# A change to a kernel

A Trainium2 kernel in raw Bass. Each change is traced through the code before it is run; then its result is given, and at the end why.

## The inputs

From the reference program:

~~~python
D_MODEL = 1024
BATCH = 1
SEQ = 1024
DEPTH = 2
DEC_BATCH = 8
DEC_SEQ = 1
PAST_LEN = 8192
PAGE_SIZE = 128
N_MIXERS = 2
N_S5_LAYERS = (DEPTH + 1) // 2
N_CONV_LAYERS = DEPTH // 2
S5_WIDTH = D_MODEL
S5_GROUP_CH = 16
S5_GROUPS = S5_WIDTH // S5_GROUP_CH
S5_STATE = 64
D_CONV = D_MODEL
CONV_W = 3
D_FF = 2816
ALPHA = (2.0 * DEPTH) ** 0.25
BETA = (8.0 * DEPTH) ** -0.25
LN_EPS = 1e-5
kernel_name = "hybrid_s5_shortconv_convffn_decode_step"
~~~

The reference program's inputs, by name, type and shape:

~~~text
x_prompt: float32 [1, 1024, 1024]
x_sample: float32 [8, 1, 1024]
c_prompt: float32 [1, 1024]
c_sample: float32 [8, 1024]
state_s5_re: float32 [1, 8, 64, 64]
state_s5_im: float32 [1, 8, 64, 64]
state_conv: float32 [1, 8, 2, 1024]
state_ffn: float32 [2, 8, 2, 5632]
w_ada: float32 [1024, 12288]
b_ada: float32 [12288]
s5_w_in: float32 [1, 1024, 1024]
s5_lam_re: float32 [1, 64, 64]
s5_lam_im: float32 [1, 64, 64]
s5_log_dt: float32 [1, 64]
s5_b_re: float32 [1, 64, 64, 16]
s5_b_im: float32 [1, 64, 64, 16]
s5_c_re: float32 [1, 64, 16, 64]
s5_c_im: float32 [1, 64, 16, 64]
s5_d: float32 [1, 1024]
s5_w_glu: float32 [1, 1024, 2048]
sc_w_in: float32 [1, 1024, 3072]
sc_conv_w: float32 [1, 3, 1024]
sc_w_out: float32 [1, 1024, 1024]
ffn_w_up: float32 [2, 1024, 5632]
ffn_conv_w: float32 [2, 3, 5632]
ffn_conv_b: float32 [2, 5632]
ffn_w_down: float32 [2, 2816, 1024]
ln_g: float32 [2, 2, 1024]
ln_b: float32 [2, 2, 1024]
~~~

## The kernel

This version passes the check below. Parts that the changes do not touch are left out, as marked.

~~~python
import math
from contextlib import ExitStack
import numpy as np
import concourse.bass as bass
from concourse import mybir
F32 = mybir.dt.float32
F32R = mybir.dt.float32r
I32 = mybir.dt.int32
ALU = mybir.AluOpType
ACT = mybir.ActivationFunctionType
D = 1024
KC = 8
SEQ = 1024
NS = 8
NT = SEQ + NS
TH = NT // 3
# ... lines 17 to 42 left out
NU = U_S5 + U_GLU + 2 * (FC * 2 + FC) + 8 * 3 + 8
UP_GLU = U_S5
UP_F0 = UP_GLU + U_GLU
UP_SC = UP_F0 + 2 * FC
UP_F1 = UP_SC + 24
N_GLU = U_S5
N_F0 = N_GLU + U_GLU
N_SC = N_F0 + 3 * FC
N_F1 = N_SC + 32
# ... lines 52 to 57 stand in the diff
KPH = 9
def bc(ap, shape):
    return ap.to_broadcast(shape)
def trunk_kernel(nc, xT, cT, wada, bada, wstream, lam, bT, cS, dT, h0T, ident, stack, eye16, pmask, lnp,
                 cwf, cwc, stf, stc, yT, sfin, ssm, fb, fs1, cb, cs1):
    ctx = ExitStack()
    with ctx:
        def sem(name):
            return ctx.enter_context(nc.semaphore(name))
        def sb(name, shape, dt=F32, stack=ctx):
            return stack.enter_context(nc.sbuf_tensor(name, shape, dt))
        pack_dram = nc.dram_tensor("s5_pack", (KC, 128, PK), F32, kind="Internal").ap()
        k0_dram = nc.dram_tensor("s5_k0", (KC, 128, 128), F32, kind="Internal").ap()
        HH = sb("HH", [128, KC, NT], F32R)
# ... lines 72 to 74 left out
        HL = sb("HL", [128, KC, NT], F32R)
        RAW = sb("RAW", [128, 2, 1024])
        ew = ExitStack()
        AW = sb("AW", [128, 8, 1024], F32, ew)
        ew.close()
        WH = sb("WH", [128, 4, 1024], F32R)
        WL = sb("WL", [128, 4, 1024], F32R)
# ... lines 82 to 84 left out
        ZERO = sb("ZERO", [128, 1])
        EPST = sb("EPST", [128, 1])
        LNP = sb("LNP", [128, 4, 2, KC])
        LC = sb("LC", [128, 4, KC])
        CWC = sb("CWC", [128, KC, 3])
        STC = sb("STC", [128, KC, 2, NS])
        CB = sb("CB", [128, KC, 10])
        early = ExitStack()
        ADA = sb("ADA", [128, 2, 2, 1024], F32, early)
# ... lines 94 to 101 stand in the diff
        H0 = sb("H0", [128, 2, NP_, NS], F32, early)
        SSM = H0
        SFIN = sb("SFIN", [128, 2, NP_], F32, early)
        DSK = sb("DSK", [128, KC], F32, early)
        E16 = sb("E16", [128, GC], F32, early)
        PM = sb("PM", [128, 4, NS], F32, early)
        PKA = sb("PKA", [128, PK], F32, early)
        PKB = PKA
        ea = ExitStack()
# ... lines 111 to 123 left out
        FIRST = [ADA[:, 0], ADA[:, 1], AW[:, 2:4], AW[:, 6:8], UALL[:, 0:2, 0:1024], UALL[:, 2:4, 0:1024],
# ... lines 125 to 143 left out
        early.close()
# ... lines 145 to 168 left out
        FB4 = [((0, 1, 0), (3, 4, 1), (2, 7, 3), (5, 6, 4))] + [((0, 2, 0), (3, 5, 2), (1, 7, 3), (4, 6, 5))] * 2
        FREE4 = (1, 2, 4, 5)
# ... lines 171 to 175 left out
        BK = [ctx.enter_context(nc.psum_tensor(f"bank{i}", [128, 512], F32)) for i in range(8)]
# ... lines 177 to 185 left out
        s_fev = sem("first_ada_partial_taken")
        s_ftr = sem("first_ada_pair_summed")
        s_fmod = sem("first_modulations_taken")
        s_b1 = sem("scale_biases_ready")
# ... lines 190 to 196 left out
        s_asum = sem("ada_pair_summed")
# ... lines 198 to 200 left out
        s_unit = sem("unit_split")
        s_up = sem("up_bank_done")
        s_ev = sem("up_bank_taken")
        s_down = sem("down_bank_done")
        s_dev = sem("down_bank_taken")
        s_low = sem("first_low_half_ready")
        s_h = sem("h_ready")
# ... lines 208 to 255 left out
        s_xr = sem("residual_ready")
# ... lines 257 to 263 left out
        s_xn = sem("half_normalized")
        s_smp = sem("sample_h_ready")
        s_hhi = sem("half_h_hi_ready")
# ... lines 267 to 276 left out
        def _(sp):
            sp.dma_start(SC[:, :, :], cT).then_inc(s_c, 16)
            for dst, src in ((LAM[:, :, :], lam), (BADA[:, :], bada), (IDN[:, :], ident), (STK[:, :], stack)):
                sp.dma_start(dst, src).then_inc(s_cst, 16)
            for p in range(4):
                for f, u in ((2 * p, 2 * p), (2 * p + 1, 8 + 2 * p)):
                    sp.dma_start(FIRST[f], wada[u:u + 2, :, :].rearrange("a p n -> p a n")).then_inc(s_first[f], 16)
# ... lines 284 to 296 left out
            for a in range(2):
                sp.dma_start(ADA[:, a], wada[ADA0 + 2 * a:ADA0 + 2 * a + 2, :, :].rearrange("a p n -> p a n"))\
                    .then_inc(s_adain[a], 16)
            def load_unit(n, slot, at=0):
                sp.wait_ge(s_unit, n - 1)
                sp.dma_start(RAW[:, slot, :], wstream[bass.ds(n + at, 1), :, :].rearrange("a p n -> p (a n)"))\
                    .then_inc(s_raw[slot], 16)
            def load_phase(n0, order, groups):
# ... lines 305 to 308 left out
                ups(n0)
                with sp.Fori(0, groups - 1) as a:
                    ups(n0 + up_n + (up_n + 2) * a)
                    for q in range(2):
                        load_unit(n0 + 2 * up_n + (up_n + 2) * a + q, q)
                for q in range(2):
                    load_unit(n0 + up_n + (up_n + 2) * (groups - 1) + q, q)
# ... lines 316 to 356 left out
            sp.wait_ge(s_unit, U_S5 + 1)
# ... lines 358 to 406 left out
        def _(pool):
# ... lines 408 to 411 left out
            def split_unit(n, slot):
                pool.wait_ge(s_raw[slot % 2], 8 * (n - slot % 2) + 16)
                pool.tensor_tensor(WH[:, slot, :], RAW[:, slot % 2, :], bc(ZERO[:, :], [128, 1024]), ALU.add).then_inc(s_hi, 1)
                pool.wait_ge(s_hi, n + 1)
                pool.tensor_tensor(WL[:, slot, :], RAW[:, slot % 2, :], WH[:, slot, :].bitcast(F32), ALU.subtract)\
                    .then_inc(s_unit, 1)
            def low_unit(n, slot):
                pool.wait_ge(s_raw[slot % 2], 8 * (n - slot % 2) + 16)
                pool.wait_ge(s_hi, n + 1)
                pool.tensor_tensor(WL[:, slot, :], RAW[:, slot % 2, :], WH[:, slot, :].bitcast(F32), ALU.subtract)\
                    .then_inc(s_unit, 1)
            def samples(p):
# ... lines 424 to 434 left out
                pool.tensor_tensor(HH[:, ks, SEQ:NT], hs, bc(ZERO[:, :].unsqueeze(2), [128, 2, NS]), ALU.add)
                pool.drain()
                pool.tensor_tensor(HL[:, ks, SEQ:NT], hs, HH[:, ks, SEQ:NT].bitcast(F32), ALU.subtract).then_inc(s_xsmp, 1)
# ... lines 438 to 488 left out
            with pool.Fori(0, 3) as a:
                for b in range(4):
                    pool.wait_ge(s_up, 3 * (4 * a + b) + 3 * 9)
                    split_unit(12 + 4 * a + b, b)
            def users():
                out = [(s_up, 3 * (n + 1)) for n in range(N_F0 - 4)]
                out += [(s_up, 3 * (N_F0 - 4) + 9 + i) for i in range(4)]
                def phase(up, dn, groups, ups):
                    seq, u, g = [], up, 0
                    def ups_(k):
                        nonlocal u
                        for _ in range(k):
                            u += 1
                            seq.append((s_up, 3 * u))
                    ups_(ups)
                    seq[0:4] = [(s_up, 3 * up + 9 + i) for i in range(4)]
# ... lines 505 to 509 left out
                out += phase(UP_F0, D_F0, FC // 2, 4)
# ... lines 511 to 519 left out
            def looped(lo, count):
                with pool.Fori(0, count) as a:
                    for q in range(12):
                        s, v = used[lo + q - 4]
                        step = 24 if s is s_up else 48
# ... lines 525 to 527 left out
            def residual(li, t):
                pool.wait_ge(s_h, 3 * li + max(t, 1) + 1)
# ... lines 530 to 534 left out
            def layer_norm(li, n):
                straight(n, n + 2)
                if li:
                    pool.wait_ge(s_hhi, 6 * li + 1)
                    pool.tensor_tensor(HL[:, 0:4, 0:TH], HF[:, 0:4, 0:TH], HH[:, 0:4, 0:TH].bitcast(F32), ALU.subtract)\
                        .then_inc(s_low, 1)
                    pool.wait_ge(s_xr, li + 1)
# ... lines 542 to 552 left out
            layer_norm(2, N_F1)
            straight(N_F1 + 6, N_F1 + 12)
            looped(N_F1 + 12, 4)
            straight(N_F1 + 60, NU)
            for t, lo, hi in ((1, 0, 4), (1, 4, KC), (2, 3, 4)):
                pool.wait_ge(s_xn, 18 + 2 * t + hi // KC + 1)
                for k in range(lo, hi):
                    xk = X[:, k, TH * t:TH * (t + 1)]
                    pool.tensor_scalar(xk, xk, LC[:, 2, k:k + 1], LC[:, 3, k:k + 1], ALU.mult, ALU.add).then_inc(s_y4, 1)
        @block.tensor
# ... lines 563 to 580 stand in the diff
                    wh = WH[:, slot, 128 * k:128 * (k + 1)]
                    wl = WL[:, slot, 128 * k:128 * (k + 1)]
                    hh, hl = HH[:, k, TH * t:TH * (t + 1)], HL[:, k, TH * t:TH * (t + 1)]
                    pe.matmul(o, wh, hh, start=k == 0, stop=False)
                    pe.matmul(o, wh, hl, start=False, stop=False)
                    m = pe.matmul(o, wl, hh, start=False, stop=k == KC - 1)
                return m
            def up_unit(n, slot, u):
                pe.wait_ge(s_unit, n + 1)
                for t in range(3):
                    pe.wait_ge(s_ev, 3 * u + t - 5)
                    up_half(slot, t, 0)
                    up_half(slot, t, 4).then_inc(s_up, 1)
            def first_partial(f):
# ... lines 595 to 613 stand in the diff
                    pe.wait_ge(s_unit, n + 1)
                    for t in range(3):
                        if t == 2:
                            pe.wait_ge(s_xsmp, p + 1)
                        m = up_half(n, t, 2 * p, 2 * p + 2)
                        if p == 3:
                            m.then_inc(s_up, 1)
            pe.wait_ge(s_silu, 2)
            for p in range(4):
                first_partial(2 * p)
# ... lines 624 to 629 stand in the diff
                    first_u(p - 2)
            first_u(2)
            first_u(3)
            pe.wait_ge(s_ones, 1)
            def s5_input(j):
                pe.wait_ge(s_w, j + 1)
                for pl in range(2):
                    for q in range(4):
                        m = pe.transpose(BK[6 + pl][:, 128 * q:128 * (q + 1)],
# ... lines 639 to 671 left out
            def first_glu(t, lo, hi):
                pe.wait_ge(s_unit, N_GLU + 1)
                pe.wait_ge(s_rot, KC)
                pe.wait_ge(s_hl, KC - 1)
                for i in range(lo, hi):
                    k = S_ORD[i]
                    wh, wl = WH[:, 0, 128 * k:128 * (k + 1)], WL[:, 0, 128 * k:128 * (k + 1)]
                    hh, hl = HH[:, k, TH * t:TH * (t + 1)], HL[:, k, TH * t:TH * (t + 1)]
                    pe.matmul(BK[t][:, 0:TH], wh, hh, start=i == 0, stop=False)
                    pe.matmul(BK[t][:, 0:TH], wh, hl, start=False, stop=False)
                    m = pe.matmul(BK[t][:, 0:TH], wl, hh, start=False, stop=i == KC - 1)
                return m
            def pair(a):
                if a:
# ... lines 686 to 692 stand in the diff
                for k in range(k0, k1):
                    wh = WH[:, n % 2, 128 * k:128 * (k + 1)]
                    wl = WL[:, n % 2, 128 * k:128 * (k + 1)]
                    hh, hl = HH[:, k, TH * t:TH * (t + 1)], HL[:, k, TH * t:TH * (t + 1)]
                    pe.matmul(o, wh, hh, start=k == 0, stop=False)
                    pe.matmul(o, wh, hl, start=False, stop=False)
                    last = pe.matmul(o, wl, hh, start=False, stop=k == KC - 1)
                return last
            pe.wait_ge(s_ev, 6)
            a = m = 0
            for n in range(KC):
# ... lines 704 to 708 left out
                for i in range(U_STEP[n]):
# ... lines 710 to 718 left out
                    pe.wait_ge(s_unit, 2 + m // 3 + 1)
                    if m > 3:
                        pe.wait_ge(s_ev, 6 + U_FREE[m])
                    third_of_u(m, 0, 4)
                    pair(a)
                    third_of_u(m, 4, 8).then_inc(s_up, 1)
# ... lines 725 to 734 left out
            def chunk_inputs(j):
# ... lines 736 to 741 left out
                for q in range(4):
                    for pl in range(2):
                        for g2 in range(2):
                            at = PK_WT + 512 * pl + 128 * q + 64 * g2
                            m = pe.matmul(BK[pl][64 * g2:64 * (g2 + 1), 128 * q:128 * (q + 1)], PKB[:, at:at + 64],
                                          UTS[min(j, 1)][:, 2 * q + g2, :], start=q == 0, stop=True, skip_group_check=True)
                m.then_inc(s_e, 1)
            def toeplitz(j):
# ... lines 750 to 752 left out
                for q in range(4):
                    for g2 in range(2):
                        m = pe.matmul(BK[2 + g2][:, 128 * q:128 * (q + 1)], UTS[min(j, 1)][:, 2 * q + g2, :], TT[:, 2 * q + g2, :],
                                      start=q == 0, stop=False, skip_group_check=True)
# ... lines 757 to 767 left out
            def outputs(j):
# ... lines 769 to 777 left out
                for q in range(4):
                    for pl in range(2):
                        for g2 in range(2):
                            rows = slice(64 * g2, 64 * (g2 + 1))
                            at = PK_CA + 576 * pl + 144 * q + 16
                            m = pe.matmul(BK[2 + g2][:, 128 * q:128 * (q + 1)], GS[rows, pl, q, 0:NCH],
                                          PKB[rows, at:at + 128], start=False, stop=True, skip_group_check=True)
# ... lines 785 to 798 left out
            pe.wait_ge(s_ev, 3 * U_S5)
            chunk_inputs(0)
            pe.wait_ge(s_mod, a)
            to_tokens(1)
            to_chunks(1)
            pe.wait_ge(s_kr, KC)
            pe.wait_ge(s_bdtev, KC)
            sample_inputs(0)
            for j in range(KC):
                n = G_SCAN[j] if j < KC - 1 else 0
                if j + 1 < KC:
# ... lines 810 to 816 stand in the diff
                    ada_sum(a, BK[7][:, 256:274])
                if j == 0:
                    toeplitz(0)
                outputs(j)
                if j == KC - 1:
                    first_glu(0, 0, 3)
                if j + 2 < KC:
# ... lines 824 to 830 stand in the diff
                    ada_sum(a + 1, BK[7][:, 256:274])
                if j + 1 < KC:
                    sample_inputs(j + 1)
                back(j)
                a += n
            first_glu(0, 3, KC - 1)
            first_glu(1, 0, KC - 1)
            pe.wait_ge(s_hl, KC)
            first_glu(0, KC - 1, KC).then_inc(s_up, 1)
            first_glu(1, KC - 1, KC).then_inc(s_up, 1)
            pe.wait_ge(s_yt, 2 * KC)
            first_glu(2, 0, KC).then_inc(s_up, 1)
            for i in range(1, U_GLU - 4):
                up_unit(N_GLU + i, i % 4, UP_GLU + i)
            def third(o, slot, t, between=None):
                for k in range(KC):
                    if between and k in between:
                        between[k]()
                    wh = WH[:, slot, 128 * k:128 * (k + 1)]
                    wl = WL[:, slot, 128 * k:128 * (k + 1)]
                    hh, hl = HH[:, k, TH * t:TH * (t + 1)], HL[:, k, TH * t:TH * (t + 1)]
                    pe.matmul(o, wh, hh, start=k == 0, stop=False)
                    pe.matmul(o, wh, hl, start=False, stop=False)
                    m = pe.matmul(o, wl, hh, start=False, stop=k == KC - 1)
                return m
            def down_item(out, slot, g0, t, o):
                for q in range(2):
                    sl = (slot + q) % 4
                    wh, wl = WH[:, sl, 128 * o:128 * (o + 1)], WL[:, sl, 128 * o:128 * (o + 1)]
                    gh, gl = GH[:, g0 + q, TH * t:TH * (t + 1)], GL[:, g0 + q, TH * t:TH * (t + 1)]
                    pe.matmul(out, wh, gh, start=q == 0, stop=False)
                    pe.matmul(out, wh, gl, start=False, stop=False)
                    m = pe.matmul(out, wl, gh, start=False, stop=q == 1)
                m.then_inc(s_down, 1)
            def down_pair(n, slot, d, chunks_ready, g0):
                pe.wait_ge(s_unit, n + 2)
                pe.wait_ge(s_g2, chunks_ready)
                for i in range(3 * KC):
                    pe.wait_ge(s_dev, d + i + 1)
                    down_item(BK[6 + i % 2][:, 0:TH], slot, g0, i // KC, i % KC)
            def part_count(li, t, var):
                return 2 * (3 * li + t) + var + 1
            def mean_part(li, t):
                if li == 0:
                    pe.wait_ge(s_row, 8 + 2 * t)
                elif t < 2:
                    pe.wait_ge(s_dev, LD_[li] + (32 if t and li == 3 else 16 * t + 24) + 2)
                else:
                    pe.wait_ge(s_xr, li + 1)
                for k in (0, 2, 4, 6, 1, 3, 5, 7):
                    g = k // 2
                    m = pe.matmul(BK[VB[li][t]][32 * g:32 * (g + 1), 0:TH], ONES[:, 0:32], X[:, k, TH * t:TH * (t + 1)],
                                  start=k % 2 == 0, stop=k % 2 == 1, skip_group_check=True)
                m.then_inc(s_part, 1)
            def mean_sum(li, t):
                pe.wait_ge(s_pev, part_count(li, t, 0))
                pe.matmul(BK[MB[li][t]][:, 0:TH], ONES[:, :], PS[:, 0, :], start=True, stop=True).then_inc(s_mean, 1)
            def variance_part(li, t):
                pe.wait_ge(s_cent, 2 * (3 * li + t) + 2)
                for h in range(2):
                    pe.wait_ge(s_sq, 2 * (3 * li + t) + h + 1)
                    for k in (4 * h, 4 * h + 2, 4 * h + 1, 4 * h + 3):
                        g = k // 2
                        m = pe.matmul(BK[MB[li][t]][32 * g:32 * (g + 1), 0:TH], ONES[:, 0:32], SQS[li][:, k, :],
                                      start=k % 2 == 0, stop=k % 2 == 1, skip_group_check=True)
                m.then_inc(s_part, 1)
            def variance_sum(li, t):
                pe.wait_ge(s_pev, part_count(li, t, 1))
                pe.matmul(BK[VB[li][t]][:, 0:TH], ONES[:, :], PS[:, 1, :], start=True, stop=True).then_inc(s_var, 1)
            def last_glu(t, lo, hi, between=None):
                ev = 3 * (UP_GLU + 12)
                for i in range(lo, hi):
                    pe.wait_ge(s_unit, N_GLU + 13 + i)
                    if i < 2:
                        pe.wait_ge(s_ev, ev - 6 + 3 * i + t + 1)
                    elif t:
                        pe.wait_ge(s_ev, ev + 4 * (t - 1) + i + 1)
                    third(BK[(t, 3 + t, 6, 7)[i]][:, 0:TH], i, t, between).then_inc(s_up, 1)
            def glu_tail():
                last_glu(0, 0, 4)
                last_glu(1, 0, 1)
                pe.wait_ge(s_ev, 3 * (UP_GLU + 12) + 4)
                mean_part(0, 0)
                last_glu(1, 1, 2, {4: lambda: mean_sum(0, 0)})
                last_glu(1, 2, 3)
                last_glu(1, 3, 4, {4: lambda: variance_part(0, 0)})
                variance_sum(0, 0)
                last_glu(2, 0, 1)
                pe.wait_ge(s_ev, 3 * (UP_GLU + 12) + 8)
                mean_part(0, 1)
                last_glu(2, 1, 2, {4: lambda: mean_sum(0, 1)})
                last_glu(2, 2, 4)
            def last_items(a, b, items):
                items(b, 24, 1, 0, 2)
                pe.wait_ge(s_ev, 3 * NUP)
                mean_part(3, 0)
                items(b, 24, 1, 2, 4)
                mean_sum(3, 0)
                items(b, 24, 1, 4, 8)
                items(a, 32, 2, 0, 2)
                variance_part(3, 0)
                items(a, 32, 2, 2, 4)
                variance_sum(3, 0)
                mean_part(3, 1)
                items(a, 32, 2, 4, 6)
                mean_sum(3, 1)
                items(a, 32, 2, 6, 8)
                items(b, 40, 2, 0, 5)
                variance_part(3, 1)
                items(b, 40, 2, 5, 7)
                variance_sum(3, 1)
                items(b, 40, 2, 7, 8)
                mean_part(3, 2)
                mean_sum(3, 2)
                variance_part(3, 2)
                variance_sum(3, 2)
            def tail(li, up_done, a, b):
                d = LD_[li]
                def items(pair, j, t, lo, hi):
                    n, slot, chunks_ready, g0 = pair
                    pe.wait_ge(s_unit, n + 2)
                    pe.wait_ge(s_g2, chunks_ready)
                    for o in range(lo, hi):
                        i = j + o
                        if i < 2:
                            pe.wait_ge(s_ev, 3 * (up_done - 1))
                        elif i < 4:
                            pe.wait_ge(s_dev, d + i - 1)
                        else:
                            pe.wait_ge(s_dev, d + i - 1)
                        down_item(BK[TB[i % 4]][:, 0:TH], slot, g0, t, o)
# ... lines 962 to 968 left out
                pe.wait_ge(s_ev, 3 * up_done)
                mean_part(li, 0)
                items(a, 24, 2, 2, 4)
                mean_sum(li, 0)
                items(a, 24, 2, 4, 8)
                items(b, 32, 1, 0, 2)
                variance_part(li, 0)
                items(b, 32, 1, 2, 4)
                variance_sum(li, 0)
                items(b, 32, 1, 4, 8)
                items(b, 40, 2, 0, 4)
                mean_part(li, 1)
                items(b, 40, 2, 4, 6)
# ... lines 982 to 1012 stand in the diff
                first_four(li, n0, u0)
                for q in range(4, up_n):
                    if q == 5:
                        pe.wait_ge(s_ev, 3 * u0 + 12)
                    up_unit(n0 + q, (n0 + q) % 4, u0 + q)
                per = up_n + 2
                pairs = []
                for i in range(groups):
                    if i < groups - 1:
                        for q in range(up_n):
                            if up_n * (i + 1) + q == 5:
                                pe.wait_ge(s_ev, 3 * u0 + 12)
                            off = up_n + per * i + q
                            up_unit(n0 + off, (n0 + off) % 4, u0 + up_n * (i + 1) + q)
                    off = (2 * up_n + per * i) if i < groups - 1 else up_n + per * i
                    pair = (n0 + off, (n0 + off) % 4, c0 + 2 * i + 2, 2 * (i % 2))
                    if i < groups - 2:
                        n, slot, chunks_ready, g0 = pair
                        down_pair(n, slot, d0 + 24 * i, chunks_ready, g0)
                    else:
                        pairs.append(pair)
                tail(li + 1, u0 + up_n * groups, *pairs)
            glu_tail()
            hidden_phase(0, N_F0, UP_F0, D_F0, C_F0, 4, FC // 2)
# ... lines 1037 to 1039 left out
        def _(act):
            act.wait_ge(s_c, 16)
            def hi_unit(n):
                slot = n % 2
                if n > 1:
                    act.wait_ge(s_up, 3 * (n - 1))
                act.wait_ge(s_raw[slot], 8 * (n - slot) + 16)
                act.activation(WH[:, slot, :], RAW[:, slot, :], ACT.Copy).then_inc(s_hi, 1)
            act.activation(SCP[:, :, 0:9], SC[:, :, :], ACT.Silu).then_inc(s_silu, 1)
            act.wait_ge(s_cst, 16 * N_CST)
            act.wait_ge(s_b1, 1)
# ... lines 1051 to 1057 stand in the diff
                    m = act.activation(MOD[:, k, :], BK[6][:, 256 + 9 * i:256 + 9 * (i + 1)], ACT.Identity,
                                       bias=BADA[:, k:k + 1])
                m.then_inc(s_fmod, 1)
                act.wait_ge(s_ftr, 2 * p + 2)
                for i in range(2):
                    k = 2 * p + i
                    act.activation(LC[:, 0, k:k + 1], BK[7][:, 256 + 9 * i:257 + 9 * i], ACT.Identity, bias=LC[:, 1, k:k + 1])
                    m = act.activation(MOD[:, 8 + k, :], BK[7][:, 256 + 9 * i:256 + 9 * (i + 1)], ACT.Identity,
                                       bias=BADA[:, 8 + k:9 + k])
                m.then_inc(s_fmod, 1)
                act.drain()
                for k in range(2 * p, 2 * p + 2):
                    act.wait_ge(s_xin[k], 16)
                    xk = XRAW[:, k, 0:SEQ]
                    act.activation(HH[:, k, 0:SEQ], xk, ACT.Identity, bias=MOD[:, k, 0:1], scale=LC[:, 0, k:k + 1])
# ... lines 1073 to 1075 left out
            def load_pair(a):
                act.dma_start(ADA[:, a % 2], wada[ADA0 + 2 * a:ADA0 + 2 * a + 2, :, :].rearrange("a p n -> p a n"))\
                    .then_inc(s_adain[a % 2], 16)
            def take_partial(a, part):
                act.wait_ge(s_ada, a + 1)
                if a + 2 < NG:
                    load_pair(a + 2)
                act.activation(EVA[:, a % 2, :], part, ACT.Copy).then_inc(s_apart, 1)
            def take_mod(a, sums):
                act.wait_ge(s_asum, a + 1)
                for i in range(2):
                    u = ADA0 + 2 * a + i
                    m = act.activation(MOD[:, u, :], sums[:, 9 * i:9 * (i + 1)], ACT.Identity, bias=BADA[:, u:u + 1])
                m.then_inc(s_mod, 1)
            def take_third(n, t):
                act.wait_ge(s_up, 3 * n + t + 1)
                b = BK[3 * n + t if n < 2 else U_BANK[3 * (n - 2) + t]]
                act.activation(UALL[:, S_ORD[n], TH * t:TH * (t + 1)], b[:, 0:TH], ACT.Copy).then_inc(s_ev, 1)
            def take_tokens(j):
                for h in range(2):
                    act.wait_ge(s_tok, 2 * j + h + 1)
                    act.activation(UTOKS[min(j, 1)][:, :, 4 * h:4 * h + 4, :].rearrange("p g s c -> p s g c"),
                                   BK[(4 if j else 2) + h][:, :].rearrange("p (s g c) -> p s g c", s=4, g=8), ACT.Copy).then_inc(s_tokev, 1)
            def take_chunks(j):
                if j > 1:
                    act.wait_ge(s_tu, j)
                for h in range(2):
                    act.wait_ge(s_ut, 2 * j + h + 1)
                    act.activation(UTS[min(j, 1)][:, 4 * h:4 * h + 4, :].rearrange("p g n -> p (g n)"),
                                   BK[(4 if j else 2) + h][:, :], ACT.Copy)\
                        .then_inc(s_utev, 1)
            def take_input(j):
                if j:
                    act.wait_ge(s_pkw, 16 * j)
                for pl in range(2):
                    act.wait_ge(s_wt, 2 * j + pl + 1)
                    act.activation(PKA[:, PK_WT + 512 * pl:PK_WT + 512 * (pl + 1)], BK[6 + pl][:, :], ACT.Copy)\
                        .then_inc(s_wtev, 1)
            def take_bd(j):
                act.wait_ge(s_bdt, j + 1)
                act.activation(PKA[:, PK_BD:PK_BD + 256], BK[7][:, 0:256], ACT.Copy).then_inc(s_bdtev, 1)
# ... lines 1117 to 1123 stand in the diff
                else:
                    act.wait_ge(s_pw, 1)
                for g2 in range(2):
                    rows = slice(64 * g2, 64 * (g2 + 1))
                    for pl in range(2):
                        m = act.activation(BD[rows, pl, :, g2, :], BB[rows, pl, 4 * j:4 * j + 4, :], ACT.Copy)
                m.then_inc(s_bd, 1)
            def sample_outputs(j):
                if j:
# ... lines 1133 to 1136 left out
                for g2 in range(2):
                    rows = slice(64 * g2, 64 * (g2 + 1))
                    for pl in range(2):
                        m = act.activation(CD[rows, pl, :, g2, :], CR[rows, pl, 4 * j:4 * j + 4, :], ACT.Copy,
# ... lines 1141 to 1187 left out
                                   ACT.Gelu_apprx_tanh).then_inc(s_yt, 1)
            def take_back(j):
                c = S_ORD[j]
                act.wait_ge(s_ysd, j + 1)
                act.activation(UALL[:, c, SEQ:NT], SQ_[:, 6, 0:8], ACT.Gelu_apprx_tanh)
                act.wait_ge(s_yb, j + 1)
                for h in range(2):
                    m = act.activation(UALL[:, c, 512 * h:512 * (h + 1)], BK[4 + h][:, :], ACT.Copy)
                m.then_inc(s_yf, 1)
# ... lines 1197 to 1203 stand in the diff
            act.wait_ge(s_unit, U_S5 + 2)
            for j in range(KC):
                n = G_SCAN[j] if j < KC - 1 else 0
                if n:
                    take_partial(a, part)
                if j + 2 < KC:
                    take_tokens(j + 2)
                if n:
                    take_mod(a, sums)
                take_y(j)
                if n > 1:
                    take_partial(a + 1, part)
                if j + 2 < KC:
                    take_chunks(j + 2)
                if n > 1:
                    take_mod(a + 1, sums)
# ... lines 1220 to 1222 left out
            def glu_rows(n, first):
                for vg in range(2):
                    if vg == 0 and not first:
                        act.wait_ge(s_row, n)
                    for t in range(3):
                        act.wait_ge(s_up, 3 * UP_GLU + 6 * n + 3 * vg + t + 1)
                        act.activation((T0, T1)[vg][:, TH * t:TH * (t + 1)], BK[3 * vg + t][:, 0:TH],
                                       (ACT.Copy, ACT.Sigmoid)[vg]).then_inc(s_ev, 1)
# ... lines 1231 to 1234 left out
            def last_glu_rows(t, lo, hi):
                for i in range(lo, hi):
                    act.wait_ge(s_up, 3 * (UP_GLU + 12) + 4 * t + i + 1)
                    act.activation((T0, T1, V0, V1)[i][:, TH * t:TH * (t + 1)], BK[(t, 3 + t, 6, 7)[i]][:, 0:TH],
                                   (ACT.Copy, ACT.Sigmoid)[i % 2]).then_inc(s_ev, 1)
            def layer_norm(li):
                last = li == 3
                cols = [slice(TH * t, TH * (t + 1)) for t in range(3)]
                def partial(t, var):
                    act.wait_ge(s_part, 2 * (3 * li + t) + var + 1)
                    b = BK[(VB, MB)[var][li][t]]
                    act.activation(PS[:, var, :], b[:, 0:TH], ACT.Copy, scale=float(D // 32)).then_inc(s_pev, 1)
# ... lines 1247 to 1254 left out
                def deviation(t):
                    if t == 2:
                        act.wait_ge(s_xn, 6 * li + 2)
# ... lines 1258 to 1260 left out
                def modulate(t, h):
                    act.wait_ge(s_xn, 2 * (3 * li + t) + h + 1)
# ... lines 1263 to 1270 left out
                def hi(t, h):
# ... lines 1272 to 1274 left out
                    if t == 2 and h == 0:
                        act.wait_ge(s_smp, li + 1)
                    k = slice(4 * h, 4 * h + 4)
                    act.activation(HH[:, k, cols[t]], HF[:, k, cols[t]], ACT.Copy).then_inc(s_hhi, 1)
# ... lines 1279 to 1282 left out
                if last:
# ... lines 1284 to 1297 left out
                    act.wait_ge(s_xn, 6 * li + 5)
                    affine(0, 3)
                    act.wait_ge(s_xn, 6 * li + 6)
# ... lines 1301 to 1338 left out
            def ffn_row(c, vg, t, b, rows):
# ... lines 1340 to 1343 left out
                act.activation(Ur[:, 2 + TH * t:2 + TH * t + w], b[:, 0:w], ACT.Copy)
                if t == 2:
                    act.activation(FB[:, bass.ds(row, 1), :].rearrange("p a b -> p (a b)"), b[:, TH - 10:TH], ACT.Copy)
                act.activation(Tr[:, TH * t:TH * (t + 1)], b[:, 0:TH], ACT.Identity,
                               bias=cwr[:, bass.ds(row, 1), 3:4].rearrange("p a b -> p (a b)"),
                               scale=cwr[:, bass.ds(row, 1), 2:3].rearrange("p a b -> p (a b)")).then_inc(s_ev, 1)
            def ffn_rows(c, u, rows_done):
                for i, vg in enumerate((1, 0)):
                    if vg == 0:
                        act.wait_ge(s_g2, rows_done)
                    for t in range(3):
                        act.wait_ge(s_up, 3 * (u + i) + t + 1)
                        ffn_row(c, vg, t, BK[3 * i + t], CROWS[0])
            def first_row(li, u0, q, t):
                act.wait_ge(s_up, 3 * u0 + 4 * t + q + 1)
                ffn_row(q // 2, 1 - q % 2, t, BK[FB4[li][q][t]], CROWS[q // 2])
# ... lines 1360 to 1362 left out
            def ffn_hi(c_all, slot, rows=CROWS[0]):
                act.wait_ge(s_prod, c_all)
                act.activation(GH[:, slot, :], rows[0], ACT.Copy).then_inc(s_ghi, 1)
            def ffn(li, u0, c0, gel0):
                def one(slot, c):
                    ffn_rows(c, u0 + 2 * c, c0 + c)
                    ffn_gelu(gel0 + c + 1)
                    ffn_hi(c0 + c + 1, slot)
                act.wait_ge(s_g2, c0)
                for q in range(2):
                    for t in range(3):
                        first_row(li, u0, q, t)
                for t in range(2):
                    for q in range(2, 4):
                        first_row(li, u0, q, t)
                ffn_gelu(gel0 + 1)
                ffn_hi(c0 + 1, 0)
                for q in range(2, 4):
                    first_row(li, u0, q, 2)
# ... lines 1382 to 1388 left out
            def short_conv(u0, c0, after_first):
                for c in range(8):
                    if c == 1:
                        after_first()
                    for q in range(3):
                        u = u0 + 3 * c + q
                        if q == 0 and c == 0:
                            act.wait_ge(s_g2, c0)
                        for t in range(3):
                            i = u - u0
                            act.wait_ge(s_up, 3 * u0 + 4 * t + i + 1 if i < 4 else 3 * u + t + 1)
                            b = BK[FB4[1][i][t] if i < 4 else 3 * (u % 2) + t]
                            dst = (U0[:, 2 + TH * t:2 + TH * (t + 1)], U1[:, 2 + TH * t:2 + TH * (t + 1)],
                                   T1[:, TH * t:TH * (t + 1)])[q]
                            act.activation(dst, b[:, 0:TH], ACT.Copy).then_inc(s_ev, 1)
                    act.wait_ge(s_prod, c0 + c + 1)
                    act.activation(GH[:, c % 4, :], T0, ACT.Copy).then_inc(s_ghi, 1)
            layer_norm(0)
            act.wait_ge(s_late, 32)
            act.wait_ge(s_h, 3)
            ffn(0, UP_F0, C_F0, 0)
            layer_norm(1)
            act.wait_ge(s_h, 6)
# ... lines 1412 to 1420 left out
            act.wait_ge(s_h, 9)
# ... lines 1422 to 1424 left out
        def _(dve):
# ... lines 1426 to 1462 left out
                tt(t[1], a[1], b[1], M)
                tt(t[2], a[0], b[1], M)
                tt(t[3], a[1], b[0], M)
                fence()
                tt(o[0], t[0], t[1], S_)
                tt(o[1], t[2], t[3], A)
                fence()
            def chunks_low(p):
                for k in range(2 * p, 2 * p + 2):
# ... lines 1472 to 1478 stand in the diff
            tt(q(4), LR, q(0), M)
            tt(q(5), LI, q(0), M)
            fence()
            exact_exp(q(6), q(4), q(1), q(2), q(3))
            rounded(q(7), q(5), 2.0 / math.pi)
            stt(q(8), q(7), -1.5703125, q(5), M, A)
            fence()
            stt(q(8), q(7), -4.837512969970703125e-4, q(8), M, A)
            fence()
# ... lines 1488 to 1705 left out
            def y_low(j):
                dve.wait_ge(s_hhy, j + 1)
                c = S_ORD[j]
                tt(HL[:, c, :], UALL[:, c, :], HH[:, c, :].bitcast(F32), S_).then_inc(s_hl, 1)
# ... lines 1710 to 1728 left out
            with dve.Fori(0, KC - 2) as n:
# ... lines 1730 to 1732 left out
                dve.wait_ge(s_ev, 3 * (UP_GLU + 2) + 6 * n)
# ... lines 1734 to 1741 left out
            dve.memset(FSA[:, 0:4, :], 0.0).then_inc(s_dev, 2)
            dve.memset(FSA[:, 4:8, :], 0.0).then_inc(s_xr, 1)
            def last_glu(t):
                p = slice(TH * t, min(TH * (t + 1), SEQ))
                c = slice(SEQ, NT)
                for i, n in enumerate(range(KC - 2, KC)):
                    a, b = ((T0, T1), (V0, V1))[i]
                    w = slice(TH * t, TH * (t + 1))
                    dve.wait_ge(s_ev, 3 * (UP_GLU + 12) + 4 * t + 2 * i + 2)
# ... lines 1751 to 1771 left out
            def take_third(d, gsec, t):
                w = TH if t < 2 else PT2
                for o in range(KC):
# ... lines 1775 to 1780 left out
                    stt(xo, b[:, 0:w], MOD[:, gsec + o, 0:1], xo, M, A).then_inc(s_dev, 1)
# ... lines 1782 to 1784 left out
            def end_down(gsec):
# ... lines 1786 to 1790 left out
                dve.memset(FSA[:, :, :], 0.0).then_inc(s_xr, 1)
            def tail_take(li, j, gsec, t, lo, hi):
                w = TH if t < 2 else PT2
                for o in range(lo, hi):
                    i = j + o
                    b = BK[TB[i % 4]]
                    dve.wait_ge(s_down, LD_[li] + i + 1)
# ... lines 1798 to 1800 left out
                    stt(xo, b[:, 0:w], MOD[:, gsec + o, 0:1], xo, M, A).then_inc(s_dev, 1)
            def layer_norm(li, gsec=None):
# ... lines 1803 to 1819 left out
                def scale(t, h):
                    x = X[:, 4 * h:4 * h + 4, cols[t]]
                    m = tt(x, x, bc(BK[MB[li][t]][:, 0:TH].unsqueeze(1), [128, 4, TH]), M)
                    m.then_inc(s_xn, 1)
                def sample_h():
# ... lines 1825 to 1834 left out
                    tt(HF[:, :, SEQ:NT], SMP[:, 1], MOD[:, o:o + 8, 1:9], A).then_inc(s_smp, 1)
                def low(t, h):
                    k = slice(4 * h, 4 * h + 4)
                    dve.wait_ge(s_hhi, 2 * (3 * li + t) + h + 1)
                    if li and t == 0:
                        dve.wait_ge(s_low, li)
                    m = tt(HL[:, k, cols[t]], HF[:, k, cols[t]], HH[:, k, cols[t]].bitcast(F32), S_)
                    if h == 1:
                        m.then_inc(s_h, 1)
# ... lines 1844 to 1925 left out
            def hidden_split(c_all, slot, rows=CROWS[0]):
                dve.wait_ge(s_ghi, c_all)
                tt(GL[:, slot, :], rows[0], GH[:, slot, :].bitcast(F32), S_).then_inc(s_g2, 1)
            def ffn_conv(cc, u0, between=None, rows=CROWS[0], taken=(3, 6)):
                cwr = CWF[:, :, :, :].rearrange("p a b c -> p (a b) c")
                for i, vg in enumerate((1, 0)):
# ... lines 1932 to 1935 left out
                    dve.wait_ge(s_ev, 3 * u0 + taken[i] + 6 * cc)
# ... lines 1937 to 1949 left out
            def ffn_work(cc, u0, c0, gel0, slot):
                ffn_conv(cc, u0)
                ffn_product(cc, gel0)
                hidden_split(c0 + 1 + cc, slot)
            def ffn(u0, c0, d0, gel0, gsec, xup, li):
# ... lines 1955 to 1957 left out
                ffn_work(0, u0, c0, gel0, 0)
                ffn_conv(1, u0, rows=CROWS[1], taken=(5, 6))
# ... lines 1960 to 1962 left out
                def two_groups(a, count):
                    for h in range(count):
                        ffn_work(4 * a + 2 + 2 * h, u0, c0, gel0, (2 + 2 * h) % 4)
                        if h == 0:
                            dve.wait_ge(s_ev, 3 * (u0 + 8) + 24 * a)
                        take_down(d0 + 48 * a + 24 * h, gsec)
                        ffn_work(4 * a + 3 + 2 * h, u0, c0, gel0, (3 + 2 * h) % 4)
# ... lines 1970 to 1972 left out
                ffn_work(FC - 2, u0, c0, gel0, (FC - 2) % 4)
                ffn_conv(FC - 1, u0, lambda: tail_take(li, 0, gsec, 0, 0, 2))
# ... lines 1975 to 1980 left out
            def short_conv(u0, c0, d0, gsec):
                def product(c):
                    dve.wait_ge(s_ev, 3 * (u0 + 3 * c + 2))
# ... lines 1984 to 1995 left out
                    dve.wait_ge(s_ev, 3 * (u0 + 3 * c + 3))
# ... lines 1997 to 2016 left out
            ffn(UP_F0, C_F0, D_F0, 0, 40, 1, 1)
# ... lines 2018 to 2112 left out
~~~

## The check

Each version is built for the chip and then run in the instruction-level simulator with its race detector on. The run must end, and the outputs must be finite and agree with the reference within bounds. A version can fail by a data race, a semaphore race, a deadlock, NaN or inf, wrong values, a read of memory that it has not written, or a refusal by the build. The simulator fills memory that was never written with NaN and refuses most reads of bytes that still belong to an earlier tile.

## Change 1, to the kernel above

~~~diff
--- before.py
+++ after.py
@@ -52,6 +52,8 @@
 D_F0, D_SC = 0, 24 * (FC // 2)
 D_F1 = D_SC + 24 * 4
 C_F0, C_SC, C_F1 = 0, FC, FC + 8
+def h_low(li, t):
+    return 3 * li + t + 1
 LD_ = (None, D_F0 + 24 * (FC // 2 - 2), D_SC + 48, D_F1 + 24 * (FC // 2 - 2))
 PK_WT, PK_CA, PK_BD, PK_CD, PK_ROT = 0, 1024, 2176, 2432, 2688
 PK = PK_ROT + 1024
@@ -94,8 +96,9 @@
         BADA = sb("BADA", [128, 96], F32, early)
         SC = sb("SC", [128, KC, 9], F32, early)
         SCP = sb("SCP", [128, KC, 32], F32, early)
-        EVA = sb("EVA", [128, 2, 256], F32, early)
+        EVA = sb("EVA", [128, 2, 128], F32, early)
         STK = sb("STK", [128, 9], F32, early)
+        STQ = sb("STQ", [128, 18], F32, early)
         UALL = sb("UALL", [128, KC, NT], F32, early)
         AP_ = sb("AP_", [128, 2, NP_, KPH], F32, early)
         RHO = sb("RHO", [128, NP_], F32, early)
@@ -563,18 +566,17 @@
         def _(pe):
             def ada_partial(a, out):
                 pe.wait_ge(s_adain[a % 2], 16 * (a // 2 + 1))
-                for i in (0, 2, 4, 6, 1, 3, 5, 7):
-                    g = i // 2
-                    m = pe.matmul(out[32 * g:32 * (g + 1), :].rearrange("p (a n) -> p a n", a=2), SCP[:, i, :],
-                                  ADA[:, a % 2, :, 128 * i:128 * (i + 1)],
-                                  start=i % 2 == 0, stop=i % 2 == 1, skip_group_check=True)
+                for i in range(4):
+                    for g in range(4):
+                        k = 4 * (g % 2) + i
+                        m = pe.matmul(out[32 * g:32 * (g + 1), :], SCP[:, k, :],
+                                      ADA[:, a % 2, g // 2, 128 * k:128 * (k + 1)],
+                                      start=i == 0, stop=i == 3, skip_group_check=True)
                 m.then_inc(s_ada, 1)
             def ada_sum(a, out):
                 pe.wait_ge(s_apart, a + 1)
-                for i in range(2):
-                    m = pe.matmul(out[:, 9 * i:9 * (i + 1)], EVA[:, a % 2, 128 * i:128 * (i + 1)], STK[:, :],
-                                  start=True, stop=True, skip_group_check=True)
-                m.then_inc(s_asum, 1)
+                pe.matmul(out, EVA[:, a % 2, :], STQ[:, :], start=True, stop=True, skip_group_check=True)\
+                    .then_inc(s_asum, 1)
             def up_half(slot, t, k0, k1=None):
                 o = BK[3 * (slot % 2) + t][:, 0:TH]
                 for k in range(k0, k1 or k0 + KC // 2):
@@ -595,19 +597,18 @@
                 pe.wait_ge(s_first[f], 16)
                 if f >= 2:
                     pe.wait_ge(s_fmod, f - 1)
-                out = BK[6 + f % 2][:, 0:256]
-                for i in (0, 2, 4, 6, 1, 3, 5, 7):
-                    g = i // 2
-                    m = pe.matmul(out[32 * g:32 * (g + 1), :].rearrange("p (a n) -> p a n", a=2), SCP[:, i, :],
-                                  FIRST[f][:, :, 128 * i:128 * (i + 1)],
-                                  start=i % 2 == 0, stop=i % 2 == 1, skip_group_check=True)
+                out = BK[6 + f % 2][:, 0:128]
+                for i in range(4):
+                    for g in range(4):
+                        k = 4 * (g % 2) + i
+                        m = pe.matmul(out[32 * g:32 * (g + 1), :], SCP[:, k, :],
+                                      FIRST[f][:, g // 2, 128 * k:128 * (k + 1)],
+                                      start=i == 0, stop=i == 3, skip_group_check=True)
                 m.then_inc(s_fprod, 1)
             def first_sum(f):
                 pe.wait_ge(s_fev, f + 1)
-                for i in range(2):
-                    m = pe.matmul(BK[6 + f % 2][:, 256 + 9 * i:256 + 9 * (i + 1)], EVA[:, f % 2, 128 * i:128 * (i + 1)],
-                                  STK[:, :], start=True, stop=True, skip_group_check=True)
-                m.then_inc(s_ftr, 1)
+                pe.matmul(BK[6 + f % 2][:, 256:274], EVA[:, f % 2, :], STQ[:, :],
+                          start=True, stop=True, skip_group_check=True).then_inc(s_ftr, 1)
             def first_u(p):
                 pe.wait_ge(s_xfree, 2 * (p + 1))
                 for n in range(2):
@@ -624,6 +625,7 @@
                 first_partial(2 * p + 1)
                 if p == 0:
                     pe.wait_ge(s_cst, 16 * N_CST)
+                    pe.wait_ge(s_b1, 1)
                 first_sum(2 * p)
                 first_sum(2 * p + 1)
                 if p > 1:
@@ -686,7 +688,7 @@
                     ada_sum(a - 1, BK[4 + (a - 1) % 2][:, 256:274])
                 if a > 1:
                     pe.wait_ge(s_mod, a - 1)
-                ada_partial(a, BK[4 + a % 2][:, 0:256])
+                ada_partial(a, BK[4 + a % 2][:, 0:128])
             def third_of_u(m, k0, k1):
                 n, t = 2 + m // 3, m % 3
                 o = BK[U_BANK[m]][:, 0:TH]
@@ -810,7 +812,7 @@
                     chunk_inputs(j + 1)
                 if n:
                     pe.wait_ge(s_mod, a)
-                    ada_partial(a, BK[7][:, 0:256])
+                    ada_partial(a, BK[7][:, 0:128])
                 if j + 2 < KC:
                     to_tokens(j + 2)
                 if n:
@@ -824,7 +826,7 @@
                     to_chunks(j + 2)
                 if n > 1:
                     pe.wait_ge(s_mod, a + 1)
-                    ada_partial(a + 1, BK[7][:, 0:256])
+                    ada_partial(a + 1, BK[7][:, 0:128])
                 if j + 1 < KC:
                     toeplitz(j + 1)
                 if n > 1:
@@ -982,31 +984,59 @@
                 mean_sum(li, 1)
                 items(b, 40, 2, 6, 8)
             def first_four(li, n0, u0):
+                def chunk(q, t, k):
+                    slot = (n0 + q) % 4
+                    wh = WH[:, slot, 128 * k:128 * (k + 1)]
+                    wl = WL[:, slot, 128 * k:128 * (k + 1)]
+                    return wh, wl, HH[:, k, TH * t:TH * (t + 1)], HL[:, k, TH * t:TH * (t + 1)]
+                def high(q, t):
+                    pe.wait_ge(s_unit, n0 + q + 1)
+                    for h in range(2):
+                        pe.wait_ge(s_hhi, 2 * (3 * li + t) + h + 1)
+                        for k in range(4 * h, 4 * h + 4):
+                            wh, wl, hh, hl = chunk(q, t, k)
+                            pe.matmul(BK[FB4[li][q][t]][:, 0:TH], wh, hh, start=k == 0, stop=False)
+                            pe.matmul(BK[FB4[li][q][t]][:, 0:TH], wl, hh, start=False, stop=False)
+                def lows(q, t):
+                    for k in range(KC):
+                        wh, wl, hh, hl = chunk(q, t, k)
+                        m = pe.matmul(BK[FB4[li][q][t]][:, 0:TH], wh, hl, start=False, stop=k == KC - 1)
+                    m.then_inc(s_up, 1)
                 def unit(q, t, between=None):
                     pe.wait_ge(s_unit, n0 + q + 1)
                     third(BK[FB4[li][q][t]][:, 0:TH], (n0 + q) % 4, t, between).then_inc(s_up, 1)
-                def middle():
-                    variance_sum(li, 1)
-                    pe.wait_ge(s_xr, li + 1)
-                    if li == 0:
-                        pe.wait_ge(s_ev, 3 * UP_F0)
-                    mean_part(li, 2)
-                pe.wait_ge(s_unit, n0 + 1)
-                pe.wait_ge(s_h, 3 * li + 1)
-                unit(0, 0, {6: lambda: variance_part(li, 1)})
-                unit(1, 0, {3: middle})
-                mean_sum(li, 2)
-                unit(2, 0)
+                high(0, 0)
+                high(1, 0)
+                variance_part(li, 1)
+                pe.wait_ge(s_h, h_low(li, 0))
+                lows(0, 0)
+                lows(1, 0)
+                variance_sum(li, 1)
+                pe.wait_ge(s_xr, li + 1)
+                if li == 0:
+                    pe.wait_ge(s_ev, 3 * UP_F0)
+                mean_part(li, 2)
+                unit(2, 0, {4: lambda: mean_sum(li, 2)})
                 unit(3, 0)
-                pe.wait_ge(s_h, 3 * li + 2)
-                unit(0, 1, {2: lambda: variance_part(li, 2), 6: lambda: variance_sum(li, 2)})
-                unit(1, 1)
+                high(0, 1)
+                variance_part(li, 2)
+                high(1, 1)
+                variance_sum(li, 2)
+                pe.wait_ge(s_h, h_low(li, 1))
+                lows(0, 1)
+                lows(1, 1)
                 pe.wait_ge(s_xn, 2 * (3 * li + 2) + 1)
                 unit(2, 1)
                 pe.wait_ge(s_xn, 2 * (3 * li + 2) + 2)
                 unit(3, 1)
-                pe.wait_ge(s_h, 3 * li + 3)
-                for q in range(4):
+                pe.wait_ge(s_smp, li + 1)
+                for q in range(2):
+                    pe.wait_ge(s_ev, 3 * u0 + FREE4[q])
+                    high(q, 2)
+                pe.wait_ge(s_h, h_low(li, 2))
+                for q in range(2):
+                    lows(q, 2)
+                for q in range(2, 4):
                     pe.wait_ge(s_ev, 3 * u0 + FREE4[q])
                     unit(q, 2)
             def hidden_phase(li, n0, u0, d0, c0, up_n, groups):
@@ -1051,7 +1081,7 @@
             for p in range(4):
                 for f in (2 * p, 2 * p + 1):
                     act.wait_ge(s_fprod, f + 1)
-                    act.activation(EVA[:, f % 2, :], BK[6 + f % 2][:, 0:256], ACT.Copy).then_inc(s_fev, 1)
+                    act.activation(EVA[:, f % 2, :], BK[6 + f % 2][:, 0:128], ACT.Copy).then_inc(s_fev, 1)
                 act.wait_ge(s_ftr, 2 * p + 1)
                 for i in range(2):
                     k = 2 * p + i
@@ -1117,7 +1147,7 @@
             def take_pair(a):
                 if a:
                     take_mod(a - 1, BK[4 + (a - 1) % 2][:, 256:274])
-                take_partial(a, BK[4 + a % 2][:, 0:256])
+                take_partial(a, BK[4 + a % 2][:, 0:128])
             def b_diagonal(j):
                 if j:
                     act.wait_ge(s_k0, j)
@@ -1197,7 +1227,7 @@
                 act.drain()
                 act.activation(HH[:, c, :], UALL[:, c, :], ACT.Copy).then_inc(s_hhy, 1)
             a = G_U
-            part, sums = BK[7][:, 0:256], BK[7][:, 256:274]
+            part, sums = BK[7][:, 0:128], BK[7][:, 256:274]
             take_tokens(1)
             act.wait_ge(s_ca, KC)
             take_chunks(1)
@@ -1472,7 +1502,12 @@
                     dve.wait_ge(s_hx, k + 1)
                     tt(HL[:, k, 0:SEQ], XRAW[:, k, 0:SEQ], HH[:, k, 0:SEQ].bitcast(F32), S_).then_inc(s_xfree, 1)
             dve.memset(SCP[:, :, 9:32], 0.0).then_inc(s_silu, 1)
+            dve.memset(STQ[:, :], 0.0)
+            fence()
             dve.wait_ge(s_cst, 16 * N_CST)
+            for u in range(2):
+                dve.tensor_copy(STQ[64 * u:64 * (u + 1), 9 * u:9 * (u + 1)], STK[64 * u:64 * (u + 1), :])
+            fence()
             ts(LC[:, 1, :], BADA[:, 8:16], 1.0, None, A).then_inc(s_b1, 1)
             LR, LI, LD = LAM[:, 0, :], LAM[:, 1, :], LAM[:, 2, :]
             exact_exp(q(0), LD, q(1), q(2), q(3))
~~~

### Trace

1. The diff in order.
- `h_low(li, t)` returns `3 * li + t + 1`.
- `EVA` shrinks from [128,2,256] to [128,2,128], and `STQ` [128,18] is added in `early`.
- `ada_partial` and `first_partial` put two wada units on separate row quadrants, 128 columns wide.
- `ada_sum` and `first_sum` become one matmul against `STQ`.
- PE gains a wait on `s_b1` at p == 0.
- `ada_partial` callers and ACT reads go from 0:256 to 0:128 on BK[4..7].
- `first_four` becomes `high` plus `lows` for units 0 and 1. It waits on `s_hhi`, `s_h` and `s_smp`, and its variance and mean calls move.
- DVE fills `STQ`.

2. Is the ada sum algebraically the same? For g=0, k runs 0..3 and for g=1, 4..7, both with `g // 2` = 0. For g=2 and 3 the same k values use unit 1. Rows 0..63 hold two half sums of unit 0 and rows 64..127 those of unit 1. `STK` adds all four 32-row groups for each sample, as the old code needed. `STQ` copies its upper rows to columns 0..8 and its lower rows to 9..17, with zero elsewhere. So `EVA.T @ STQ` is [128,18]: unit 0 in 0:9, unit 1 in 9:18. That matches `sums[:, 9 * i:9 * (i + 1)]` and `256 + 9 * i`.

3. Can interleaved starts clear each other? At i=0 all four groups start, in quadrants 0, 1, 2 and 3 of one bank. The Trainium skill's PSUM page limits a start's clearing to the bank × quadrants written, so four open groups coexist. Each closes at i=3. The later sum at 256:274 starts after the partial is complete, and ACT has copied it (`s_fev` or `s_apart`). The values survive.

4. Operands: lhsT `SCP[:, k, :]` is [128,32], rhs is [128,128], out is [32,128]. The sum has lhsT [128,128], rhs [128,18], out [128,18]. All are F32, SBUF in and PSUM out. `FIRST[f][:, g // 2, ...]` fits the two-unit views printed. These are legal.

5. Who writes `STQ` before `first_sum(0)`? DVE runs memset, `fence()`, the wait for all `s_cst` loads, two copies, `fence()`, then the `LC` op that increments `s_b1`. The copies start at partitions 0 and 64 on both sides. PE waits `s_b1 >= 1` at p == 0 before any sum. DVE waits only for loads there, so no cycle forms. `SCP` columns 9:32 are still guarded by `s_silu` 2.

6. `EVA` reuse: ACT overwrites half f%2 after `s_fprod` f+1. On PE, `first_sum(f-2)` precedes `first_partial(f)`, and matmuls complete in order. For pairs, `ada_sum(a-2)` precedes `ada_partial(a)`. No stale read arises. Space drops by 1024 bytes and grows by 72, so the total shrinks. `early` tensors after `STQ` shift against the later overlay. The overlay's layout is left out, and nothing printed makes the shift unsafe.

7. Now `first_four`: are the increments of `s_up` in the order that consumers count? ACT waits `3 * u0 + 4 * t + q + 1`. At t=0 the increments come from lows 0, lows 1, unit 2, unit 3. The same order holds at t=1 and t=2, giving 12. The pool's `3 * up + 9 + i` matches the third round too.

8. Does t=2 deadlock? `high(0,2)` waits ev+1 and `high(1,2)` waits ev+2. ACT reaches those with `s_up` +1 and +5, already posted. ACT's third row of q=0 needs +9, which `lows(0,2)` posts. Unit 2 waits ev+4 only after that. FREE4 = (1,2,4,5) is met in order.

9. Are accumulations kept apart? For li=0, banks 0 and 3 are open at t=0, 1 and 4 at t=1, and 0 and 1 at t=2. For li 1 and 2 the pairs are 0/3, 2/5 and 0/2. Each pair is in distinct banks. `high` starts at k=0, and `lows` stops at k=7 without a start. The statistics written in between use MB/VB, whose table is left out. In the old order, bank 0 was open during `variance_part(li, 1)`. Bank 3 was open during `variance_sum` and already written while ACT could still be reading the MB partial. So neither new t=0 overlap needs a newly distinct bank. At t=1, bank q0 was open across both statistics of t=2, and q1 is newly open only across `variance_sum(li, 2)`. That one writes VB[li][2], and the waits on `s_xn` before units on banks 7 and 6 suggest t=2 statistics live there.

10. Are HH and HL ready? `high(q,t)` waits `s_hhi` 2(3li+t)+h+1 per half before reading k=4h..4h+3. These are the counts DVE's `low` uses. ACT's `hi(2,0)` itself waits `s_smp`, so sample columns are included. `lows` follow `s_h` at 3li+t+1, from `low(t,1)`; the pool's half is covered since DVE waits `s_low`. Unit 2 and 3 at each t come after the same `s_h`.

11. Do earlier statistics create a cycle? `variance_part(li, 1)` now precedes the wait for low(0), and `variance_part(li, 2)` and its sum precede low(1); those waits are weaker than before. `high(1,0)` needs unit n0+1, which `straight(n, n + 2)` makes first. `mean_sum(li, 2)` now sits behind unit n0+2's wait. Whether the pool's split of n0+2 can depend on that mean lies in unprinted lines 542 to 552. A direct dependency is not visible.

12. Bank 0 at t=0 for li 1 and 2 is now written after `s_hhi` rather than `s_h`. Could tail item 44 or 45 still be in it? Item 47's wait, `d + i - 1`, proves items through 43 taken. TB and DVE's take order against `scale(0, h)` are left out. If bank 0 is in TB and its take follows `scale(0, h)`, a race exists. For a t=0 statistics bank instead, scale precedes modulate and `hi`, so `s_hhi` covers it. This stays open.

13. Weighing: the ada rewrite closes exactly, and the counts and banks in `first_four` agree. The riskiest new access is `high(0, 0)` writing bank 0, closed as far as printed by the `s_hhi` wait behind `scale`. A race there ranks first among possible failures, and a cycle through unit n0+2 second. Neither is shown by a printed line, so the forecast is a pass with moderate doubt.

Verdict before the run: it passes the check (chance of passing: 62 in 100).

### Result

The version failed with a data race.

~~~text
PsumBankConflict: PSUM bank conflict (core 0): PE WRITE(bank0) and the earlier DVE READ(bank0) both use PSUM bank 0, partitions 0-31, and nothing orders them: the earlier instruction is DVE instruction #586 and engine PE is only synchronized with DVE instructions through #585.
Prior Instruction I-22000 : DVE TensorTensor out=[dt.float32@X_set+4128:[[8256, 128], [1032, 4], [1, 344]]] in=[dt.float32@X_set+4128:[[8256, 128], [1032, 4], [1, 344]], dt.float32@bank0_set:[[512, 128], [0, 4], [1, 344]]] op=AluOpType.mult  update:S[half_normalized]++1
Current Instruction I-5437 :  PE Matmult wait:S[half_h_hi_ready]>=1 out=[dt.float32@bank0_set:[[512, 128], [1, 344]]] in=[dt.float32r@HH_set:[[8256, 128], [1, 344]], dt.float32r@WH_set:[[4096, 128], [1, 128]]] start_tensor_calc=True stop_tensor_calc=False tile_size=(128, 128) tile_position=(0, 0) 
~~~

## Trying a fix

DVE #586 is `scale(0, 1)` of layer norm 0: it reads bank 0, `MB[0][0]`, for X elements from 4128, chunks 4 to 7. PE is known to have passed only DVE #585. PE's matmul waits `half_h_hi_ready` >= 1, which follows `scale(0, 0)` alone. `high` replaced a start behind `s_h`, reached after both scales. It needs both `s_xn` counts of the third before its `start` matmul; the full count also guards `high` at t=1, likely in statistics banks. Waiting for both `s_hhi` halves would delay the start unnecessarily. For li 1 and 2, step 12's open risk remains: bank 0 likely holds tail item 44. Its take makes `s_dev` reach `LD_[li] + 45 + 2`, so `high(0, 0)` needs that count too.

~~~diff
--- before.py
+++ after.py
@@ -992,4 +992,5 @@
                 def high(q, t):
                     pe.wait_ge(s_unit, n0 + q + 1)
+                    pe.wait_ge(s_xn, 2 * (3 * li + t) + 2)
                     for h in range(2):
                         pe.wait_ge(s_hhi, 2 * (3 * li + t) + h + 1)
@@ -1006,4 +1007,6 @@
                     pe.wait_ge(s_unit, n0 + q + 1)
                     third(BK[FB4[li][q][t]][:, 0:TH], (n0 + q) % 4, t, between).then_inc(s_up, 1)
+                if li:
+                    pe.wait_ge(s_dev, LD_[li] + 47)
                 high(0, 0)
                 high(1, 0)
~~~

The `s_xn` wait orders both scale reads before the bank is started. It adds no new dependency: the second `s_hhi` wait in `high` already needs that scale through `modulate`. The `s_dev` wait covers the likely tail bank, and item 44 is issued before `first_four`, though DVE's take order is left out. A cycle through unit n0+2 and `mean_sum(li, 2)`, or a later bank conflict, could still show. A pass is more likely than not. Chance of passing: 77 in 100.

The patched version passed the check.

The run confirms that the patched version passes the check; it was not run on a chip. The `s_xn` line cures the reported pair and gives up the overlap of the first chunks' matmuls with the second `scale`. At t=2 it repeats an earlier wait. The `s_dev` line rests on a guess at left-out lines: no run tested it alone, so neither its need nor tail item 44's bank is proven. For the reported pair, asking for the second `s_hhi` count before the first matmul would also do.

## Why change 1 failed

The deciding rule is in the Trainium skill's PSUM page: two engines in one bank × quadrant at once raise `PSUM_COLLISION`. Before the change, `s_h` protected these lines: `low(0, 1)` raises it only after waiting for the second count of `s_hhi`, hence behind both scales. A chip is exposed to that collision, and to a scale factor overwritten before it is read; not run there.

The trace in hindsight. Step 12 went wrong: "scale precedes modulate and `hi`, so `s_hhi` covers it". It treated `scale` as one event, while the printed `scale(t, h)` reads the same bank once per half. Step 10 had itself noted that `high` waits per half. Step 12 also looked only at li 1 and 2.

For li=0, `mean_part(0, 0)` starts once banks 0, 3, 6 and 7 are taken, and the `last_glu` items for t=1 and t=2, the first of them issued just before it, use 1, 4, 2, 5, 6 and 7. That leaves 0 and 3 for the t=0 statistics, exactly the banks of `high(0, 0)` and `high(1, 0)`. Step 13 repeats the false closure.

Step 12's other question, tail items 44 and 45, stayed open. Its count through 43 is right, given the initial `s_dev` increment of 2. The patched version waits for `LD_[li] + 47`, which proves item 44 taken.

To carry over. When a PE write to a reused PSUM bank moves from a whole-tile semaphore to a per-half one, check that the first half's count also implies every earlier read and write of that bank, in the quadrants written, by every other engine.
